# A change to a kernel

A Trainium2 kernel in Tile for eight cores. Each change is traced through the code before it is run; then its result is given, and at the end why.

## The inputs

From the reference program:

~~~python
D_MODEL = 1024
BATCH = 1
SEQ = 1024
DEPTH = 1
N_Q_HEADS = 16
N_KV_HEADS = 4
HEAD_DIM = 64
ROT_DIM = HEAD_DIM // 4
ROPE_THETA = 500000.0
WINDOW = 128
BLOCK = 128
CONV_DIM = D_MODEL
CONV_WIDTH = 31
D_FF = 4 * D_MODEL
N_BRANCH = 2
EPS = 1e-6
Q_W = N_Q_HEADS * HEAD_DIM
KV_W = N_KV_HEADS * HEAD_DIM
GATE_W = N_BRANCH * D_MODEL
IN_W = Q_W + 2 * KV_W + 2 * CONV_DIM + GATE_W
kernel_name = "hybrid_swa_sink_conformer_conv_gated_block"
_drawn_inputs = setup_float32
def setup_float32(seed: int = 0) -> dict:
    key = jax.random.key(0)
    ks = jax.random.split(key, 20)
    f32 = jnp.float32
    n = lambda k, shape, scale: jax.random.normal(k, shape, f32) * scale
    L = DEPTH
    return {
        "x": n(ks[0], (BATCH, SEQ, D_MODEL), 1.0),
        "norm1_g": 1.0 + n(ks[1], (L, D_MODEL), 0.02),
        "w_in": n(ks[2], (L, D_MODEL, IN_W), D_MODEL ** -0.5),
        "gate_b": n(ks[3], (L, GATE_W), 0.02),
        "q_norm_g": 1.0 + n(ks[4], (L, HEAD_DIM), 0.02),
        "k_norm_g": 1.0 + n(ks[5], (L, HEAD_DIM), 0.02),
        "sinks": n(ks[6], (L, N_Q_HEADS), 0.5),
        "w_attn_out": n(ks[7], (L, Q_W, D_MODEL), Q_W ** -0.5),
        "conv_w": n(ks[8], (L, CONV_WIDTH, CONV_DIM), CONV_WIDTH ** -0.5),
        "conv_b": n(ks[9], (L, CONV_DIM), 0.02),
        "conv_norm_g": 1.0 + n(ks[10], (L, CONV_DIM), 0.02),
        "conv_norm_b": n(ks[11], (L, CONV_DIM), 0.02),
        "w_conv_out": n(ks[12], (L, CONV_DIM, D_MODEL), CONV_DIM ** -0.5),
        "w_out": n(ks[13], (L, D_MODEL, D_MODEL), D_MODEL ** -0.5),
        "norm2_g": 1.0 + n(ks[14], (L, D_MODEL), 0.02),
        "w_up": n(ks[15], (L, D_MODEL, D_FF), D_MODEL ** -0.5),
        "w_down": n(ks[16], (L, D_FF, D_MODEL), D_FF ** -0.5),
    }
def setup_float32(seed=0):
    import zlib
    import numpy as np
    out = dict(_drawn_inputs(seed))
    spreads = {}
    factors = {'norm1_g': 6.23,
     'gate_b': 8.0,
     'q_norm_g': 8.0,
     'k_norm_g': 8.0,
     'sinks': 200.0,
     'conv_b': 15.528,
     'conv_norm_g': 79.833,
     'conv_norm_b': 76.433,
     'norm2_g': 8.784}
    for name, (base, spread) in spreads.items():
        noise = np.random.default_rng([zlib.crc32(name.encode()), seed]).standard_normal(out[name].shape)
        drawn = base * np.exp(spread * noise) if base else spread * noise
        out[name] = __import__('jax').numpy.asarray(drawn.astype(out[name].dtype))
    for name, factor in factors.items():
        out[name] = (out[name] * factor).astype(out[name].dtype)
    return out
def setup_inputs():
    return {k: jnp.asarray(v).astype(jnp.bfloat16) for k, v in setup_float32(0).items()}
~~~

## The kernel

This version passes the check below. Parts that the changes do not touch are left out, as marked.

~~~python
import functools
import numpy as np
import concourse.bass as bass
from concourse import mybir
from concourse.libnrt import (
    TRN2_NUM_CORES_PER_NODE,
    PhysicalAddress,
    get_dma_mask_from_physical,
    logical_to_physical_core_id,
)
from concourse.kernels.custom_comms.operand import DstId, remote_transfer
NODE = TRN2_NUM_CORES_PER_NODE
ALU = mybir.AluOpType
ACTF = mybir.ActivationFunctionType
BF = mybir.dt.bfloat16
F32 = mybir.dt.float32
I32 = mybir.dt.int32
EPS = 1e-6
SYNC = mybir.DependencyInfo(mybir.DependencyClass.Sync, mybir.DependencyReason.DATA)
NEG = -1.0e30
RING = 9
NARROW = (12, 13, 14, 15)
CHUNKS = (256, 256, 256, 256)
ALL8 = ("core_a", "core_b", "hbm")
def input_shard_spec():
    return {
        "x": (None, ALL8, None),
        "w_up": (None, None, "hbm"),
        "w_down": (None, "hbm", None),
    }
@functools.cache
def phys_map(par):
    return {
        logical_to_physical_core_id(lg, par, trn_type="TRN2"): lg for lg in range(NODE)
    }
@functools.cache
def inv_map(par):
    return {v: k for k, v in phys_map(par).items()}
def low_engines(mask, n):
    got = [e for e in range(16) if mask >> e & 1][:n]
    assert len(got) == n
    return sum(1 << e for e in got)
@functools.cache
def route(par, phys, r, n):
    lg = phys_map(par)[phys]
    pd = inv_map(par)[lg - lg % 8 + r]
    return pd, low_engines(get_dma_mask_from_physical(phys, pd), n)
@functools.cache
def n_arms():
    same = all(
        phys_map(0)[p] == phys_map(1)[p]
        and all(route(0, p, r, 8) == route(1, p, r, 8) for r in range(8))
        for p in range(NODE)
    )
    return NODE if same else 4 * NODE
def send(tc, cc, sem, src, dst_of, rank_of, n, arrivals=None):
    for arm in tc.SwitchCoreId([mybir.EngineType.Pool], n=n_arms()):
        rank = arm.logical % 8
        pd, mask = route(arm.node_id_4 & 1, arm.pa.phys, rank_of(rank), n)
        pa = PhysicalAddress.from_phys(pd)
        cc.remote_dma_fused(
            [
                remote_transfer(
                    dst_ids=[DstId(rid=pa.rid, pnc=pa.pnc)],
                    dma_engine_mask=mask,
                    remote_sem=sem.sem,
                    src=src,
                    dst=dst_of(rank),
                )
            ]
        )
        if arrivals is not None and rank == 0:
            cc.wait_inc(sem, arrivals[0], acquire=arrivals[1])
def rope_table():
    inv = 1.0 / (np.float32(500000.0) ** (np.arange(0, 16, 2, dtype=np.float32) / 16))
    pos = np.arange(1024, dtype=np.float32)
    ang = (pos[:, None] * inv[None, :].astype(np.float32)).astype(np.float32)
    c, s = np.cos(ang), np.sin(ang)
    t = np.zeros((8, 128, 34), np.float32)
    t[:, :, 0:16] = np.concatenate([c, c], 1).reshape(8, 128, 16)
    t[:, :, 16:32] = np.concatenate([-s, s], 1).reshape(8, 128, 16)
    t[1:, :, 32] = 1.0
    t[0, :, 33] = NEG
    return t
def bc(ap, shape):
    return ap.to_broadcast(shape)
def kernel(tc, ins, outs):
    nc = tc.nc
    ET = mybir.EngineType
    with (
        tc.sbuf_pool(name="cst", bufs=1) as cst,
        tc.sbuf_pool(name="wts", bufs=1) as wts,
        tc.sbuf_pool(name="act", bufs=1) as act,
        tc.psum_pool(name="psp", bufs=1) as psp,
        tc.manual_schedule(engines={ET.PE, ET.Activation, ET.DVE, ET.Pool}),
    ):
        emit(tc, nc, ins, outs[0][0], cst, wts, act, psp)
def emit(tc, nc, ins, out, cst, wts, act, psp):
    V, S, G, T = nc.vector, nc.scalar, nc.gpsimd, nc.tensor
    w_in = ins["w_in"][0].rearrange("(k p) f -> p k f", p=128)
    LNEXP, EXPTANH = "natural_log_exp_and_others", "exp_and_others"
    S.preload_act_table_set(LNEXP)
    def ps_f32(name):
        return psp.tile([128, 512], F32, name=name, tag="b", bufs=6)
    def ps_tr(name):
        return psp.tile([128, 8, 128], BF, name=name, tag="t", bufs=2)
    def flat(ap):
        return ap.rearrange("p i n -> p (i n)")
    x_sb = act.tile([128, 1024], BF, name="x_sb", tag="xs")
    nc.sync.dma_start(out=x_sb[:], in_=ins["x"][0])
    cvec = cst.tile([8, 5, 128], BF, name="cvec")
    def vec(i, nm, eng=G):
        eng.dma_start(
            out=cvec[:, i, :], in_=ins[nm][0].rearrange("(t p) -> t p", p=128)
        )
    vec(0, "norm1_g", nc.scalar)
    cw = cst.tile([32, 1024], BF, name="cw")
    V.memset(cw[:], 0.0)
    gqs = cst.tile([128, 64], BF, name="gqs")
    gks = cst.tile([128, 64], BF, name="gks")
    snk_b = cst.tile([128, 16], BF, name="snk_b")
    nc.scalar.dma_start(out=gks[:], in_=ins["k_norm_g"][0].partition_broadcast(128))
    ident = cst.tile([128, 128], BF, name="ident")
    warm = cst.tile([128, 128], BF, name="warm")
    V.memset(warm[:], 0.0)
    G.memset(ident[:], 1.0)
    G.affine_select(
        out=ident[:],
        in_=ident[:],
        compare_op=ALU.is_equal,
        fill=0.0,
# ... lines 132 to 135 left out
    hrecv = act.tile([128, 8, 32], BF, name="hrecv")
    kvr = act.tile([128, 772], BF, name="kvr")
    hTp = act.tile([128, 8, 128], BF, name="hTp")
    tgR = act.tile([128, 2, 4, 128], BF, name="tgR")
    hpart = act.tile([128, 8, 128], BF, name="hpart")
    prec = [act.tile([128, 512], BF, name=f"prec{c}") for c in range(2)]
    allo = [act.tile([128, 8, n], BF, name=f"allo{c}") for c, n in enumerate(CHUNKS)]
    glu = act.tile([128, 8, 164], BF, name="glu")
    with tc.collective(
        replica_groups=[list(range(8))],
        shared_outs=[hrecv[:], glu[:, 4:8, :], kvr[:], hpart[:], hTp[:], tgR[:]]
        + [p[:] for p in prec]
        + [a[:] for a in allo],
        sems=8 + len(CHUNKS),
    ) as cc:
        tab_d = nc.inline_tensor(rope_table(), name="rope_tab")
        tab = cst.tile([128, 34], F32, name="tab")
        pid = nc.gpsimd.partition_id()
        G.dma_start(
            out=tab[:],
            in_=tab_d[bass.ds(pid, 1), :, :].rearrange("a p f -> p (a f)"),
        )
        gbv = cst.tile([8, 128], BF, name="gbv")
        for b in range(2):
            G.dma_start(
                out=gbv[4 * b : 4 * b + 4, :],
                in_=ins["gate_b"][0, bass.ds(pid % 2 * 512 + b * 1024, 512)].rearrange(
                    "(t p) -> t p", p=128
                ),
            )
        sp_id = nc.sync.partition_id()
        sp_half = sp_id % 2 * 512
        in_flight = []
        def later(out, in_):
            return lambda: nc.sync.dma_start(out=out, in_=in_)
        small = [later(gqs[:], ins["q_norm_g"][0].partition_broadcast(128))]
        small.append(later(snk_b[:], ins["sinks"][0].partition_broadcast(128)))
        for i, nm in enumerate(("conv_b", "conv_norm_g", "conv_norm_b")):
            for a, o in enumerate((sp_half, 512 - sp_half)):
                src = ins[nm][0, bass.ds(o, 512)].rearrange("(t p) -> t p", p=128)
                small.append(later(cvec[4 * a : 4 * a + 4, 2 + i, :], src))
        src = ins["norm2_g"][0].rearrange("(t p) -> t p", p=128)
        small.append(later(cvec[:, 1, :], src))
        def queue(out, in_):
            d = nc.sync.dma_start(out=out, in_=in_)
            depth = 2 if len(in_flight) in NARROW else 3
            if len(in_flight) >= depth:
                tc.add_manual_dep(d.ins, in_flight[-depth].ins.name, SYNC)
            in_flight.append(d)
            if len(in_flight) > 2:
                for put in small[:2]:
                    put()
                del small[:2]
        def load(shape, name, src):
            w = wts.tile(shape, BF, name=name, tag="wa", bufs=RING)
            n = shape[1] // 2
            for a in range(2):
                queue(w[:, a * n : a * n + n, :], src[:, a * n : a * n + n, :])
            return w
        wg = []
        def load_gate(b, half):
            if not half:
                wg.append(
                    wts.tile([128, 8, 512], BF, name=f"wg{b}", tag="wa", bufs=RING)
                )
            c0 = 3584 + b * 1024 + half * 256
            queue(
                wg[b][:, :, half * 256 : half * 256 + 256],
                w_in[:, :, bass.ds(sp_half + c0, 256)],
            )
        wkv = load([128, 8, 512], "wkv", w_in[:, :, 1024:1536])
        for a, o in enumerate((sp_half, 512 - sp_half)):
            nc.sync.dma_start(
                out=cw[0:31, a * 512 : a * 512 + 512],
                in_=ins["conv_w"][0][:, bass.ds(o, 512)],
            )
        wq, wc = [], []
        for j in range(2):
            cs = slice(j * 512, (j + 1) * 512)
            wq.append(load([128, 8, 512], f"wq{j}", w_in[:, :, cs]))
            w = wts.tile([128, 8, 2, 256], BF, name=f"wc{j}", tag="wa", bufs=RING)
            for h in (1, 0):
                c0 = 1536 + h * 1024 + j * 256
                queue(w[:, :, h, :], w_in[:, :, bass.ds(sp_half + c0, 256)])
            wc.append(w)
        for b in range(2):
            for half in range(2):
                load_gate(b, half)
        mask = cst.tile([128, 256], F32, name="mask")
        G.memset(mask[:], 0.0)
        G.affine_select(
            out=mask[:, 0:128],
            in_=mask[:, 0:128],
            compare_op=ALU.is_ge,
# ... lines 230 to 234 left out
        G.affine_select(
            out=mask[:, 128:256],
            in_=mask[:, 128:256],
            compare_op=ALU.is_ge,
            fill=NEG,
            base=0,
            pattern=[[-1, 128]],
            channel_multiplier=1,
        )
        ones_d = cst.tile([128, 128], BF, name="ones_d")
        G.memset(ones_d[:], 1.0 / 1024)
        epst = cst.tile([128, 1], F32, name="epst")
        V.memset(epst[:], EPS)
        def rsqrt(o, i):
            S.activation(o, i, ACTF.Ln, bias=epst[:])
            S.activation(o, o, ACTF.Exp, scale=-0.5)
        kvo = act.tile([128, 772], BF, name="kvo")
        vo = kvo[:, 512:772].rearrange("p (h d) -> p h d", h=4)
        vr = kvr[:, 512:772].rearrange("p (h d) -> p h d", h=4)
        G.memset(vo[:, :, 64:65], 1.0)
        G.memset(glu[:, 0:4, 160:164], 0.0)
        gluP = act.tile([128, 4, 164], BF, name="gluP", tag="c3")
        G.memset(gluP[:, :, 0:32], 0.0)
        G.memset(gluP[:, :, 160:164], 0.0)
        def pair(r):
            return r ^ 1
        def after(r):
            return (r + 1) % 8
        def even(r):
            return r if r % 2 else (r + 2) % 8
        junk = act.tile([128, 1024], BF, name="n1_sq", tag="b2", bufs=3)
        ss1 = act.tile([128, 1], F32, name="ss1")
        rs1 = act.tile([128, 1], F32, name="rs1")
        S.activation(junk[:], x_sb[:], ACTF.Square, scale=1.0 / 32, accum_out=ss1[:])
        rsqrt(rs1[:], ss1[:])
        pw = psp.tile([128, 128], F32, name="pw", tag="t", bufs=2)
        def keep_warm(n):
            for _ in range(n):
                T.matmul(pw[:], lhsT=warm[:], rhs=warm[:], start=True, stop=True)
        keep_warm(24)
        ptx = psp.tile([128, 8, 128], BF, name="ptx", tag="b", bufs=6)
        for k in range(8):
            T.transpose(ptx[:, k, :], x_sb[:, k * 128 : (k + 1) * 128], ident[:])
        xT = act.tile([128, 8, 128], BF, name="xT")
        ptc = psp.tile([128, 8, 128], BF, name="ptc", tag="b", bufs=6)
        T.transpose(ptc[:, 0, 0:8], cvec[:, 0, :], ident[0:8, 0:8])
        cv = cst.tile([128, 6, 8], F32, name="cv")
        h_bf = act.tile([128, 1024], BF, name="h_bf", tag="b2", bufs=3)
        V.tensor_scalar(h_bf[:], x_sb[:], rs1[:], None, op0=ALU.mult)
        V.tensor_copy(cv[:, 0, :], ptc[:, 0, 0:8])
        hT = act.tile([128, 8, 128], BF, name="hT")
        pts = [ps_tr("pt_h0"), ps_tr("pt_h1")]
        for k in (0, 1, 2, 5, 6, 7, 3, 4):
            T.transpose(
                pts[k // 5][:, k, :], h_bf[:, k * 128 : (k + 1) * 128], ident[:]
            )
        V.tensor_tensor(
            hT[:, 0:5], pts[0][:, 0:5], bc(cv[:, 0, 0:5].unsqueeze(2), [128, 5, 128]),
            op=ALU.mult,
        )
        for k in range(5, 8):
            S.mul(hT[:, k, :], pts[1][:, k, :], cv[:, 0, k : k + 1])
        send(tc, cc, cc.sems[0], hT[:], lambda r: hTp[:], pair, 16)
        ptw = ps_tr("ptw")
        for i in range(8):
            T.transpose(
                ptw[:, i, 0:32], cw[:, i * 128 : (i + 1) * 128], ident[0:32, 0:32]
            )
        wT = cst.tile([128, 8, 32], F32, name="wT")
        S.mul(wT[:], ptw[:, :, 0:32], 0.5)
        i4 = cst.tile([128, 32], BF, name="i4")
        with nc.allow_low_precision("0/1 sum"):
            V.tensor_reduce(
                out=i4[:],
                in_=ident[:].rearrange("p (t c) -> p c t", t=4),
                axis=mybir.AxisListType.X,
                op=ALU.add,
            )
        w4 = cst.tile([128, 8, 4, 8], F32, name="w4")
        for t in range(4):
# ... lines 315 to 318 left out
                )
        d4 = wts.tile([128, 8, 32, 32], BF, name="d4", tag="d4")
        def taps(i, eng):
            eng.tensor_tensor(
                d4[:, i],
                bc(w4[:, i].rearrange("p q g -> p (q g)").unsqueeze(2), [128, 32, 32]),
                bc(i4[:].unsqueeze(1), [128, 32, 32]),
                op=ALU.mult,
            )
        for i in range(2, 4):
            taps(i, G)
        def proj(name, w):
            p = ps_f32(name)
            for k in range(8):
                T.matmul(
                    p[:],
                    lhsT=hT[:, k, :],
                    rhs=w[:, k, :],
                    start=(k == 0),
                    stop=(k == 7),
                )
            return p
        gqk = cst.tile([128, 20, 64], F32, name="gqk")
        V.tensor_copy(gqk[:, 16:20, :], bc(gks[:].unsqueeze(1), [128, 4, 64]))
        pkv = proj("pkv", wkv)
        T.transpose(ptc[:, 5, 0:8], gbv[:], ident[0:8, 0:8])
        qkf = act.tile([128, 20, 64], F32, name="qkf", tag="w5", bufs=2)
        qks = act.tile([128, 20, 64], F32, name="qks", tag="w5", bufs=2)
        qkb = act.tile([128, 20, 64], BF, name="qkb", tag="c1")
        ssq = act.tile([128, 20], F32, name="ssq")
        rsq = act.tile([128, 20], F32, name="rsq")
        ra = act.tile([128, 20, 16], F32, name="ra")
        rb = act.tile([128, 20, 16], F32, name="rb")
        kd = act.tile([128, 4, 2, 64], BF, name="kd")
        qT = act.tile([128, 8, 128], BF, name="qT")
        def qk_sq(p, h0, n):
            hs = slice(h0, h0 + n)
            pv = p[:, 0 : n * 64].rearrange("p (h d) -> p h d", d=64)
            S.activation(qks[:, hs, :], pv, ACTF.Square, scale=0.125)
        def qk_rms(p, h0, n):
            hs = slice(h0, h0 + n)
            V.reduce_sum(out=ssq[:, hs], in_=qks[:, hs, :], axis=mybir.AxisListType.X)
            rsqrt(rsq[:, hs], ssq[:, hs])
        def qk_scale(p, h0, n):
            hs = slice(h0, h0 + n)
            pv = p[:, 0 : n * 64].rearrange("p (h d) -> p h d", d=64)
            V.tensor_tensor(
                qkf[:, hs, :], pv, bc(rsq[:, hs].unsqueeze(2), [128, n, 64]), op=ALU.mult
            )
        def qk_rope(h0, n, E, parts=(0, 1)):
            for part in parts:
                (rope_a, rope_b)[part](slice(h0, h0 + n), n, E)
        def rope_a(hs, n, E):
            E.tensor_tensor(
                ra[:, hs, :], qkf[:, hs, 0:16], gqk[:, hs, 0:16], op=ALU.mult
            )
            E.tensor_tensor(qkb[:, hs, :], qkf[:, hs, :], gqk[:, hs, :], op=ALU.mult)
        def rope_b(hs, n, E):
            for a in range(2):
                E.tensor_tensor(
                    rb[:, hs, a * 8 : a * 8 + 8],
                    ra[:, hs, 8 - a * 8 : 16 - a * 8],
                    bc(tab[:, 16 + a * 8 : 24 + a * 8].unsqueeze(1), [128, n, 8]),
                    op=ALU.mult,
                )
            E.tensor_tensor(
                ra[:, hs, :],
                ra[:, hs, :],
                bc(tab[:, 0:16].unsqueeze(1), [128, n, 16]),
                op=ALU.mult,
            )
            E.tensor_tensor(qkb[:, hs, 0:16], ra[:, hs, :], rb[:, hs, :], op=ALU.add)
        snk = cst.tile([128, 16], F32, name="snk")
        tgO = act.tile([128, 2, 4, 128], BF, name="tgO")
        tgP = act.tile([128, 2, 4, 128], BF, name="tgP", tag="c2")
        def gates_mm(b, src, name, p=None, tiles=range(4)):
            p = p or ps_f32(f"pgt{name}{b}")
            for i in tiles:
                for k in range(8):
                    T.matmul(
                        p[:, i * 128 : (i + 1) * 128],
                        lhsT=wg[b][:, k, i * 128 : (i + 1) * 128],
                        rhs=src[:, k, :],
                        start=(k == 0),
                        stop=(k == 7),
                    )
            return p
        def gates_act(b, p, dst, tiles=range(4)):
            for i in tiles:
                S.activation(
                    dst[:, b, i, :],
                    p[:, i * 128 : (i + 1) * 128],
                    ACTF.Tanh,
                    bias=cv[:, 5, 4 * b + i : 4 * b + i + 1],
                    scale=0.5,
                )
        hsend = act.tile([128, 8, 32], BF, name="hsend")
        x4 = act.tile([128, 8, 4, 160], BF, name="x4", tag="x4")
        def conv_mm(c, src, name, p=None, hs=(1, 0)):
            p = p or ps_f32(f"pc{name}{c}")
            for h in hs:
                for i in range(2):
                    for k in range(8):
                        T.matmul(
                            p[:, h * 256 + i * 128 : h * 256 + (i + 1) * 128],
                            lhsT=wc[c][:, k, h, i * 128 : (i + 1) * 128],
                            rhs=src[:, k, :],
                            start=(k == 0),
                            stop=(k == 7),
                        )
            return p
        def conv_sig(name, p):
            sg = act.tile([128, 256], F32, name=f"sg{name}", tag="f2", bufs=4)
            S.activation(sg[:], p[:, 256:512], ACTF.Tanh, scale=0.5)
            return sg
        def conv_glu(dst, c, p, sg):
            V.scalar_tensor_tensor(
                dst[:, 2 * c : 2 * c + 2, 32:160],
                sg[:].rearrange("p (i n) -> p i n", i=2),
                1.0,
                p[:, 0:256].rearrange("p (i n) -> p i n", i=2),
                op0=ALU.add,
                op1=ALU.mult,
            )
        def spread(ts, lo, hi):
            v, s, g = V.tensor_copy, S.copy, G.tensor_copy
            on = ((v, v, v, v), (v, v, v, v), (s, s, s, g), (v, v, g, g))
            for t in range(4):
                for q in range(4):
                    a, b = max(lo - t, 0), min(hi - t, 160)
                    on[t][q](
                        x4[32 * t : 32 * t + 32, ts, q, a:b],
                        glu[32 * q : 32 * q + 32, ts, a + t : b + t],
                    )
        mx = act.tile([128, 16], F32, name="mx")
        ngm = act.tile([128, 16], F32, name="ngm")
        esk = act.tile([128, 16], F32, name="esk")
        den = act.tile([128, 16], F32, name="den")
        at = act.tile([128, 1024], BF, name="at", tag="b2", bufs=3)
        def scores_mm(g):
            pe, po = ps_f32(f"pse{g}"), ps_f32(f"pso{g}")
            for part, kk in ((1, kvo), (0, kvr)):
                for j in range(4):
                    h = 4 * g + j
                    rows = slice(64 * (j % 2), 64 * (j % 2) + 64)
                    p = po if j % 2 else pe
                    o = (j // 2) * 256 + part * 128
                    T.matmul(
                        p[:, o : o + 128],
                        lhsT=qT[rows, h // 2, :],
                        rhs=kk[rows, g * 128 : g * 128 + 128],
                        start=True,
                        stop=True,
                    )
            return pe, po
        def softmax(g, pe, po):
            sm, pb = softmax_v(g, pe, po)
            softmax_s(g, sm, pb)
            return pb
        def softmax_v(g, pe, po, mid=None):
            gs = slice(4 * g, 4 * g + 4)
            sm = act.tile([128, 4, 256], F32, name=f"sm{g}", tag="sm", bufs=2)
            pb = act.tile([128, 4, 256], BF, name=f"pb{g}", tag="pb", bufs=2)
            for j in range(4):
                if mid and j == 2:
                    mid()
                h = 4 * g + j
                p = po if j % 2 else pe
                o = (j // 2) * 256
                V.tensor_tensor_reduce(
                    sm[:, j, :],
                    p[:, o : o + 256],
                    mask[:],
                    1.0,
                    -3.0e38,
                    op0=ALU.add,
                    op1=ALU.max,
                    accum_out=mx[:, h : h + 1],
                )
            V.tensor_tensor(mx[:, gs], mx[:, gs], snk[:, gs], op=ALU.max)
            V.tensor_scalar(ngm[:, gs], mx[:, gs], -1.0, None, op0=ALU.mult)
            V.tensor_tensor(esk[:, gs], snk[:, gs], mx[:, gs], op=ALU.subtract)
            return sm, pb
        def softmax_s(g, sm, pb, heads=range(4)):
            gs = slice(4 * g, 4 * g + 4)
            for j in heads:
                h = 4 * g + j
                S.activation(pb[:, j, :], sm[:, j, :], ACTF.Exp, bias=ngm[:, h : h + 1])
            if 3 in heads:
                S.activation(esk[:, gs], esk[:, gs], ACTF.Exp)
        def probs_t(g, pb):
            pt = ps_tr(f"pt_p{g}")
            for j in range(4):
                for b in range(2):
                    T.transpose(
                        pt[:, 2 * j + b, :], pb[:, j, b * 128 : b * 128 + 128], ident[:]
                    )
            pT = act.tile([128, 8, 128], BF, name=f"pT{g}", tag="pT", bufs=2)
            V.tensor_copy(pT[:], pt[:])
            return pT
        def pv_mm(g, pT):
            pv = ps_f32(f"pv{g}")
            pvv = pv[:, 0:260].rearrange("p (h d) -> p h d", h=4)
            for j in range(4):
                for b, vv in ((0, vr), (1, vo)):
                    T.matmul(
                        pvv[:, j, :],
                        lhsT=pT[:, 2 * j + b, :],
                        rhs=vv[:, g, :],
                        start=(b == 0),
                        stop=(b == 1),
                    )
            return pvv
        def pv_out(g, pvv):
            gs = slice(4 * g, 4 * g + 4)
            V.tensor_tensor(den[:, gs], pvv[:, :, 64], esk[:, gs], op=ALU.add)
            V.reciprocal(den[:, gs], den[:, gs])
            V.tensor_tensor(
                at[:, g * 256 : g * 256 + 256].rearrange("p (h d) -> p h d", h=4),
                pvv[:, :, 0:64],
                bc(den[:, gs].unsqueeze(2), [128, 4, 64]),
                op=ALU.mult,
            )
        atT = act.tile([128, 8, 128], BF, name="atT", tag="c1")
        def at_trans(half):
            pt = ps_tr(f"pt_a{half}")
            for k in range(4 * half, 4 * half + 4):
                T.transpose(pt[:, k, :], at[:, k * 128 : (k + 1) * 128], ident[:])
            hf = slice(4 * half, 4 * half + 4)
            V.tensor_copy(atT[:, hf, :], pt[:, hf, :])
        y_bf = act.tile([128, 8, 128], BF, name="y_bf", tag="c3")
        y2 = act.tile([128, 8, 128], BF, name="y2", tag="b2", bufs=3)
        def q_trans(h0):
            pt = ps_tr(f"pt_q{h0}")
            for j in range(4):
                T.transpose(
                    pt[:, j, :],
                    qkb[:, h0 + 2 * j : h0 + 2 * j + 2, :].rearrange("p h d -> p (h d)"),
                    ident[:],
                )
            V.tensor_copy(qT[:, h0 // 2 : h0 // 2 + 4, :], pt[:, 0:4, :])
        def conv_square(half):
            hf = slice(half * 4, half * 4 + 4)
            V.tensor_tensor(y2[:, hf], y_bf[:, hf], y_bf[:, hf], op=ALU.mult)
        def conv_evac(half, py):
            for ii in range(4):
                i = half * 4 + ii
                S.activation(
                    y_bf[:, i, :],
                    py[:, ii * 128 : ii * 128 + 128],
                    ACTF.Identity,
                    bias=cv[:, 2, i : i + 1],
                )
        def conv_half(half, py=None, tiles=range(4), between=None):
            py = py or ps_f32(f"py{half}")
            for ii in tiles:
# ... lines 575 to 588 left out
        mu = act.tile([128, 128], F32, name="mu")
        var = act.tile([128, 128], F32, name="var")
        rstd = act.tile([128, 128], F32, name="rstd")
        yn = act.tile([128, 8, 128], F32, name="yn", tag="w5", bufs=2)
        zh = act.tile([128, 8, 128], F32, name="zh", tag="w5", bufs=2)
        th = act.tile([128, 8, 128], BF, name="th", tag="b2", bufs=3)
        yc = act.tile([128, 8, 128], BF, name="yc")
        def ln_stats():
# ... lines 597 to 606 left out
            V.tensor_copy(mu[:], pst[:, 0:128])
            V.tensor_tensor(var[:], mu[:], mu[:], op=ALU.mult)
            V.tensor_tensor(var[:], pst[:, 128:256], var[:], op=ALU.subtract)
            V.tensor_scalar(var[:], var[:], 0.0, None, op0=ALU.max)
            rsqrt(rstd[:], var[:])
            for h, E in enumerate((V, G)):
                hf = slice(h * 4, h * 4 + 4)
                E.tensor_tensor(
                    yn[:, hf],
# ... lines 616 to 619 left out
        def ln_scale(h, E):
            hf = slice(h * 4, h * 4 + 4)
            E.tensor_tensor(
                yn[:, hf], yn[:, hf], bc(rstd[:].unsqueeze(1), [128, 4, 128]), op=ALU.mult
            )
        def ln_b(tiles, E):
            for i in tiles:
                g, b = cv[:, 3, i : i + 1], cv[:, 4, i : i + 1]
                E.tensor_scalar(zh[:, i], yn[:, i], g, b, op0=ALU.mult, op1=ALU.add)
        def ln_c(hf):
            V.scalar_tensor_tensor(
                yc[:, hf], th[:, hf], 1.0, zh[:, hf], op0=ALU.add, op1=ALU.mult
            )
        qk_sq(pkv, 16, 4)
        qk_rms(pkv, 16, 4)
        V.tensor_scalar(cv[:, 5, :], ptc[:, 5, 0:8], 0.5, None, op0=ALU.mult)
        S.copy(vo[:, :, 0:64], pkv[:, 256:512].rearrange("p (h d) -> p h d", h=4))
        pq0 = proj("pq0", wq[0])
        qk_scale(pkv, 16, 4)
        qk_rope(16, 4, V)
        for a in range(2):
            V.tensor_copy(kd[:, :, a, :], qkb[:, 16:20, :])
        qk_sq(pq0, 0, 8)
        S.copy(xT[:], ptx[:])
        cc.wait_inc(cc.sems[0], 16, acquire=[hTp[:]])
        pco0 = conv_mm(0, hT, "o", hs=(1,))
        pt = ps_tr("pt_k")
        for g in range(4):
            T.transpose(pt[:, g, :], kd[:, g].rearrange("p a d -> p (a d)"), ident[:])
        S.copy(kvo[:, 0:512], flat(pt[:, 0:4, :]))
        send(tc, cc, cc.sems[1], kvo[:], lambda r: kvr[:], after, 8)
        pcp0 = conv_mm(0, hTp, "p", hs=(1,))
        V.tensor_scalar(
            gqk[:, 0:16, :],
            bc(gqs[:].unsqueeze(1), [128, 16, 64]),
            0.125,
            None,
            op0=ALU.mult,
        )
        qk_rms(pq0, 0, 8)
        taps(0, V)
        conv_mm(0, hT, "o", pco0, (0,))
        S.preload_act_table_set(EXPTANH)
        sgo = conv_sig("o0", pco0)
        conv_mm(0, hTp, "p", pcp0, (0,))
        sgp = conv_sig("p0", pcp0)
        S.preload_act_table_set(LNEXP)
        for i in range(1, 5):
            T.transpose(ptc[:, i, 0:8], cvec[:, i, :], ident[0:8, 0:8])
        qk_scale(pq0, 0, 8)
        qk_rope(0, 8, V)
        for i in (4, 5, 1):
            taps(i, G)
        conv_glu(glu, 0, pco0, sgo)
        conv_glu(gluP, 0, pcp0, sgp)
        spread(slice(0, 2), 32, 164)
        V.tensor_copy(cv[:, 1:3, :], ptc[:, 1:3, 0:8])
        V.tensor_scalar(cv[:, 3:5, :], ptc[:, 3:5, 0:8], 0.5, None, op0=ALU.mult)
        V.tensor_copy(snk[:], snk_b[:])
        V.tensor_scalar(
            mask[:, 0:128], mask[:, 0:128], tab[:, 33:34], None, op0=ALU.add
        )
        pq1 = proj("pq1", wq[1])
        q_trans(0)
        pcp1 = conv_mm(1, hTp, "p", hs=(1,))
        qk_sq(pq1, 8, 8)
        qk_rms(pq1, 8, 8)
        S.preload_act_table_set(EXPTANH)
        cc.wait_inc(cc.sems[1], 8, acquire=[kvr[:]])
        s0 = scores_mm(0)
        b0 = softmax_v(0, *s0)
        qk_scale(pq1, 8, 8)
        qk_rope(8, 8, G, (0,))
        s1 = scores_mm(1)
        conv_mm(1, hTp, "p", pcp1, (0,))
        softmax_s(0, *b0, range(2))
        sgp = conv_sig("p1", pcp1)
        softmax_s(0, *b0, range(2, 4))
        def partner_glu():
            conv_glu(gluP, 1, pcp1, sgp)
            V.tensor_copy(hsend[:, 0:4], gluP[:, :, 128:160])
        b1 = softmax_v(1, *s1, partner_glu)
        send(tc, cc, cc.sems[11], gluP[:], lambda r: glu[:, 4:8, :], pair, 16)
        send(tc, cc, cc.sems[2], hsend[:, 0:4], lambda r: hrecv[:, 0:4], even, 8)
        pco1 = conv_mm(1, hT, "o")
        sgo = conv_sig("o1", pco1)
        conv_glu(glu, 1, pco1, sgo)
        V.tensor_copy(hsend[:, 4:8], glu[:, 0:4, 128:160])
        qk_rope(8, 8, G, (1,))
        send(tc, cc, cc.sems[2], hsend[:, 4:8], lambda r: hrecv[:, 4:8], after, 8)
        softmax_s(1, *b1)
        pT0 = probs_t(0, b0[1])
        pgo0 = gates_mm(0, hT, "o")
        spread(slice(2, 4), 32, 164)
        v0 = pv_mm(0, pT0)
        q_trans(8)
        pgp0 = gates_mm(0, hTp, "p")
        cc.wait_inc(cc.sems[11], 16, acquire=[glu[:, 4:8, :]])
        spread(slice(4, 8), 32, 164)
        s2 = scores_mm(2)
        gates_act(0, pgo0, tgO)
        cc.wait_inc(cc.sems[2], 16, acquire=[hrecv[:]])
        V.tensor_scalar(glu[:, :, 0:32], hrecv[:], tab[:, 32:33], None, op0=ALU.mult)
        spread(slice(0, 8), 0, 32)
        taps(6, G)
        pT1 = probs_t(1, b1[1])
        pgp1 = gates_mm(1, hTp, "p")
        b2 = softmax_v(2, *s2)
        gates_act(0, pgp0, tgP)
        gates_act(1, pgp1, tgP)
        send(tc, cc, cc.sems[3], tgP[:], lambda r: tgR[:], pair, 16)
        gxT = act.tile([128, 8, 128], BF, name="gxT", tag="xs")
        G.tensor_tensor(
            gxT[:], xT[:], bc(cv[:, 1, :].unsqueeze(2), [128, 8, 128]), op=ALU.mult
        )
        softmax_s(2, *b2)
        pv_out(0, v0)
        py0 = conv_half(0, tiles=range(1))
        v1 = pv_mm(1, pT1)
        s3 = scores_mm(3)
        pv_out(1, v1)
        b3 = softmax_v(3, *s3)
        taps(7, V)
        conv_half(0, py0, range(1, 4))
        conv_evac(0, py0)
        softmax_s(3, *b3)
        S.preload_act_table_set(LNEXP)
        pT2 = probs_t(2, b2[1])
        conv_square(0)
        cg2 = cst.tile([128, 8], F32, name="cg2")
        V.tensor_scalar(cg2[:], cv[:, 1, :], 0.5, None, op0=ALU.mult)
        py1 = conv_half(1, tiles=range(1))
        pgo1 = gates_mm(1, hT, "o", tiles=range(1))
        conv_half(1, py1, tiles=range(1, 2))
        pT3 = probs_t(3, b3[1])
# ... lines 755 to 760 left out
        conv_square(1)
        gates_mm(1, hT, "o", pgo1, tiles=range(1, 2))
        at_trans(0)
        at_trans(1)
        ln_stats()
        gates_mm(1, hT, "o", pgo1, tiles=range(2, 4))
        S.preload_act_table_set(EXPTANH)
        ln_scale(1, G)
        ln_scale(0, V)
        ln_b(range(4), V)
        ln_b(range(6, 8), G)
        ln_b(range(4, 6), V)
        for hf in (slice(0, 2), slice(2, 4), slice(4, 6), slice(6, 8)):
            S.activation(th[:, hf], zh[:, hf], ACTF.Tanh)
        gates_act(1, pgo1, tgO)
        for hf in (slice(0, 4), slice(4, 6), slice(6, 8)):
            ln_c(hf)
        def sq_w(nm):
            src = ins[nm][0].rearrange("(k p) f -> p k f", p=128)
            return [
                load([128, 8, 512], f"{nm}{j}", src[:, :, bass.ds(o, 512)])
                for j, o in enumerate((sp_half, 512 - sp_half))
            ]
        wao = sq_w("w_attn_out")
        wco = []
        for j, o in enumerate((sp_half, 512 - sp_half)):
            w = wts.tile([128, 8, 512], BF, name=f"wco{j}", tag="wa", bufs=RING)
            for a, r in enumerate((sp_half, 512 - sp_half)):
                src = ins["w_conv_out"][0][bass.ds(r, 512), bass.ds(o, 512)]
                queue(
                    w[:, 4 * a : 4 * a + 4, :],
                    src.rearrange("(k p) f -> p k f", p=128),
                )
            wco.append(w)
        wo = []
        for j in range(2):
            w = wts.tile([128, 8, 512], BF, name=f"wo{j}", tag="wa", bufs=RING)
            for a, o in enumerate((sp_half, 512 - sp_half)):
                queue(
                    w[:, 4 * a : 4 * a + 4, :],
                    ins["w_out"][0][bass.ds(o, 512), j * 512 : j * 512 + 512].rearrange(
                        "(k p) f -> p k f", p=128
                    ),
                )
            wo.append(w)
        wu_src = ins["w_up"][0].rearrange("(k p) f -> p k f", p=128)
        wu = [
            load([128, 8, 512], f"wu{j}", wu_src[:, :, j * 512 : (j + 1) * 512])
            for j in range(4)
        ]
        wd_src = ins["w_down"][0].rearrange("(k p) f -> p k f", p=128)
        wd8 = wts.tile([128, 8, 1024], BF, name="wd8", tag="d4")
        for j in range(4):
            queue(wd8[:, 2 * j : 2 * j + 2, :], wd_src[:, 2 * j : 2 * j + 2, :])
        wdt = [
            load([128, 4, 1024], f"wd{j}", wd_src[:, 8 + 4 * j : 12 + 4 * j, :])
            for j in range(2)
        ]
        def wd_k(k, cs):
            if k >= 8:
                return wdt[k // 4 - 2][:, k % 4, cs]
            return wd8[:, k, cs]
        mrg = act.tile([128, 8, 128], BF, name="mrg", tag="b2", bufs=3)
        def branch_mm(br, j, p, tiles, ks=range(8), c0=0):
            w, src = ((wao, atT), (wco, yc))[br]
            for n, i in enumerate(tiles):
                for k in ks:
                    T.matmul(
                        p[:, c0 + n * 128 : c0 + n * 128 + 128],
                        lhsT=w[j][:, k, i * 128 : (i + 1) * 128],
                        rhs=src[:, k, :],
                        start=(k == 0),
                        stop=(k == 7),
                    )
        def branch_gate(br, j, p, a, n):
            mt = act.tile([128, n * 128], F32, name=f"m{br}{j}{a}", tag="f2", bufs=4)
            V.scalar_tensor_tensor(
                mt[:],
                flat((tgR if j else tgO)[:, br, a : a + n]),
                1.0,
                p[:, 0 : n * 128],
                op0=ALU.add,
                op1=ALU.mult,
            )
            return mt
# ... lines 846 to 850 left out
        for h in range(3):
            branch_mm(1, h // 2, pcs[h], (h % 2 * 2,), range(4))
        cc.wait_inc(cc.sems[3], 16, acquire=[tgR[:]])
        ma.append(branch_gate(0, 1, pas[1], 0, 4))
        for h in range(4):
# ... lines 856 to 865 left out
        x1 = act.tile([128, 1024], F32, name="x1", tag="w5", bufs=2)
        x1T = act.tile([128, 8, 128], BF, name="x1T", tag="b2", bufs=3)
        ss2 = act.tile([128, 1], F32, name="ss2")
        rs2 = act.tile([128, 1], F32, name="rs2")
        junk = act.tile([128, 1024], BF, name="junk2", tag="b2", bufs=3)
        hown = act.tile([128, 8, 128], BF, name="hown", tag="c2")
        po = [ps_f32(f"po{j}") for j in range(5)]
        def wo_mm(i, ks):
            o = i // 5 * 128
            for k in ks:
                T.matmul(
                    po[i % 5][:, o : o + 128],
                    lhsT=wo[i // 4][:, k, i % 4 * 128 : i % 4 * 128 + 128],
                    rhs=mrg[:, k, :],
                    start=(k == 0),
                    stop=(k == 7),
                )
        def h_own(i):
            o = i // 5 * 128
            V.scalar_tensor_tensor(
                hown[:, i, :],
                po[i % 5][:, o : o + 128],
                cg2[:, i : i + 1],
                gxT[:, i, :],
                op0=ALU.mult,
                op1=ALU.add,
            )
        def x1_t(j):
            n = 2 if j < 3 else 1
            two = slice(j, j + 6 if n > 1 else j + 1, 5)
            V.scalar_tensor_tensor(
                x1T[:, two],
                po[j][:, 0 : n * 128].rearrange("p (i n) -> p i n", i=n),
                0.5,
                xT[:, two],
                op0=ALU.mult,
                op1=ALU.add,
            )
# ... lines 904 to 916 left out
        def x1_own():
            pt = ps_tr("pt_x1")
            for k in range(8):
                T.transpose(pt[:, k, :], x1T[:, k, :], ident[:])
            S.activation(
                junk[:], flat(pt[:]), ACTF.Square, scale=1.0 / 32, accum_out=ss2[:]
            )
            V.tensor_scalar(rs2[:], ss2[:], EPS, None, op0=ALU.add)
            V.reciprocal(rs2[:], rs2[:])
            return flat(pt[:])
        u_all = act.tile([128, 2, 16, 128], BF, name="u_all", tag="x4")
        def up_mm(p, j, i, ks, hh):
            for k in ks:
                T.matmul(
                    p[:, i * 128 : (i + 1) * 128],
                    lhsT=wu[j][:, k, i * 128 : (i + 1) * 128],
                    rhs=hh[:, k, :],
                    start=(k == 0),
                    stop=(k == 7),
                )
        for ui, hh in enumerate((hown, hpart)):
            if ui == 1:
                cc.wait_inc(cc.sems[4], 16, acquire=[hpart[:]])
                ps = [None] * 4
            else:
# ... lines 942 to 945 left out
            for j in range(4):
# ... lines 947 to 949 left out
                ur = act.tile([128, 512], F32, name=f"ur{ui}{j}", tag="f2", bufs=4)
# ... lines 951 to 956 left out
        psend = act.tile([128, 2, 512], BF, name="psend", tag="c3")
# ... lines 958 to 978 left out
        c0 = 0
        for c, n in enumerate(CHUNKS):
# ... lines 981 to 990 left out
            if c0 % 512 == 0:
                h = c0 // 512
                cc.wait_inc(cc.sems[5 + h], 16, acquire=[prec[h][:]])
                c2 = slice(c0, c0 + 512)
                V.scalar_tensor_tensor(
                    x1[:, c2], prec[h][:], rs2[:], px1[:, c2], op0=ALU.mult, op1=ALU.add
                )
            o = act.tile([128, n], BF, name=f"o{c}")
# ... lines 999 to 1015 left out
~~~

## The check

Each version is built for the chip and then run in the instruction-level simulator with its race detector on. The run must end, and the outputs must be finite and agree with the reference within bounds. A version can fail by a data race, a semaphore race, a deadlock, NaN or inf, wrong values, a read of memory that it has not written, or a refusal by the build. The simulator fills memory that was never written with NaN and refuses most reads of bytes that still belong to an earlier tile. Tile gives a tile its slot at its first write; tiles of one tag take their slots in the order in which the code first writes them, while other ready work may be reordered; a deadlock over slots is found when the kernel is built. The race detector takes semaphore waits and drains, with what follows from them, as order. Queue order serves between TensorE's matmuls and transposes, except in the row-tile case below; on another engine it does not order a compute instruction's write after an earlier compute instruction's read, whatever the distance. It also counts as data races, when nothing orders them, two engines on one PSUM bank and 32-partition quadrant, reads included; two matmuls from different row tiles of one tiling mode into one bank and quadrant; and two Pool instructions in which different Q7 cores both read or both write the same 16 partitions, the cores being counted from each operand's start partition. A wait on an engine's compute instruction covers its earlier compute instructions. Most reads of SBUF or PSUM bytes last written under another tensor's name are refused, padding included.

## Change 1, to the kernel above

~~~diff
--- before.py
+++ after.py
@@ -19,7 +19,7 @@
 SYNC = mybir.DependencyInfo(mybir.DependencyClass.Sync, mybir.DependencyReason.DATA)
 NEG = -1.0e30
 RING = 9
-NARROW = (12, 13, 14, 15)
+NARROW = (9, 10, 11, 12)
 CHUNKS = (256, 256, 256, 256)
 ALL8 = ("core_a", "core_b", "hbm")
 def input_shard_spec():
@@ -203,21 +203,22 @@
                 wg[b][:, :, half * 256 : half * 256 + 256],
                 w_in[:, :, bass.ds(sp_half + c0, 256)],
             )
-        wkv = load([128, 8, 512], "wkv", w_in[:, :, 1024:1536])
+        def load_conv(j):
+            w = wts.tile([128, 8, 2, 256], BF, name=f"wc{j}", tag="wa", bufs=RING)
+            for h in (1, 0):
+                c0 = 1536 + h * 1024 + j * 256
+                queue(w[:, :, h, :], w_in[:, :, bass.ds(sp_half + c0, 256)])
+            return w
+        wc = [load_conv(0)]
         for a, o in enumerate((sp_half, 512 - sp_half)):
             nc.sync.dma_start(
                 out=cw[0:31, a * 512 : a * 512 + 512],
                 in_=ins["conv_w"][0][:, bass.ds(o, 512)],
             )
-        wq, wc = [], []
-        for j in range(2):
-            cs = slice(j * 512, (j + 1) * 512)
-            wq.append(load([128, 8, 512], f"wq{j}", w_in[:, :, cs]))
-            w = wts.tile([128, 8, 2, 256], BF, name=f"wc{j}", tag="wa", bufs=RING)
-            for h in (1, 0):
-                c0 = 1536 + h * 1024 + j * 256
-                queue(w[:, :, h, :], w_in[:, :, bass.ds(sp_half + c0, 256)])
-            wc.append(w)
+        wkv = load([128, 8, 512], "wkv", w_in[:, :, 1024:1536])
+        wq = [load([128, 8, 512], "wq0", w_in[:, :, 0:512])]
+        wc.append(load_conv(1))
+        wq.append(load([128, 8, 512], "wq1", w_in[:, :, 512:1024]))
         for b in range(2):
             for half in range(2):
                 load_gate(b, half)
@@ -241,6 +242,8 @@
             pattern=[[-1, 128]],
             channel_multiplier=1,
         )
+        mhalf = cst.tile([128, 8], F32, name="mhalf")
+        G.memset(mhalf[:], -0.5)
         ones_d = cst.tile([128, 128], BF, name="ones_d")
         G.memset(ones_d[:], 1.0 / 1024)
         epst = cst.tile([128, 1], F32, name="epst")
@@ -302,6 +305,7 @@
             )
         wT = cst.tile([128, 8, 32], F32, name="wT")
         S.mul(wT[:], ptw[:, :, 0:32], 0.5)
+        S.preload_act_table_set(EXPTANH)
         i4 = cst.tile([128, 32], BF, name="i4")
         with nc.allow_low_precision("0/1 sum"):
             V.tensor_reduce(
@@ -325,8 +329,7 @@
                 bc(i4[:].unsqueeze(1), [128, 32, 32]),
                 op=ALU.mult,
             )
-        for i in range(2, 4):
-            taps(i, G)
+        taps(2, G)
         def proj(name, w):
             p = ps_f32(name)
             for k in range(8):
@@ -340,8 +343,6 @@
             return p
         gqk = cst.tile([128, 20, 64], F32, name="gqk")
         V.tensor_copy(gqk[:, 16:20, :], bc(gks[:].unsqueeze(1), [128, 4, 64]))
-        pkv = proj("pkv", wkv)
-        T.transpose(ptc[:, 5, 0:8], gbv[:], ident[0:8, 0:8])
         qkf = act.tile([128, 20, 64], F32, name="qkf", tag="w5", bufs=2)
         qks = act.tile([128, 20, 64], F32, name="qks", tag="w5", bufs=2)
         qkb = act.tile([128, 20, 64], BF, name="qkb", tag="c1")
@@ -358,7 +359,8 @@
         def qk_rms(p, h0, n):
             hs = slice(h0, h0 + n)
             V.reduce_sum(out=ssq[:, hs], in_=qks[:, hs, :], axis=mybir.AxisListType.X)
-            rsqrt(rsq[:, hs], ssq[:, hs])
+            V.tensor_scalar(rsq[:, hs], ssq[:, hs], EPS, None, op0=ALU.add)
+            G.tensor_tensor(rsq[:, hs], rsq[:, hs], mhalf[:, 0:n], op=ALU.pow)
         def qk_scale(p, h0, n):
             hs = slice(h0, h0 + n)
             pv = p[:, 0 : n * 64].rearrange("p (h d) -> p h d", d=64)
@@ -630,25 +632,26 @@
             V.scalar_tensor_tensor(
                 yc[:, hf], th[:, hf], 1.0, zh[:, hf], op0=ALU.add, op1=ALU.mult
             )
+        pco0 = conv_mm(0, hT, "o")
+        sgo = conv_sig("o0", pco0)
+        conv_glu(glu, 0, pco0, sgo)
+        spread(slice(0, 2), 32, 164)
+        pkv = proj("pkv", wkv)
+        T.transpose(ptc[:, 5, 0:8], gbv[:], ident[0:8, 0:8])
         qk_sq(pkv, 16, 4)
         qk_rms(pkv, 16, 4)
+        taps(3, G)
         V.tensor_scalar(cv[:, 5, :], ptc[:, 5, 0:8], 0.5, None, op0=ALU.mult)
         S.copy(vo[:, :, 0:64], pkv[:, 256:512].rearrange("p (h d) -> p h d", h=4))
-        pq0 = proj("pq0", wq[0])
+        cc.wait_inc(cc.sems[0], 16, acquire=[hTp[:]])
+        pcp0 = conv_mm(0, hTp, "p")
+        S.copy(xT[:], ptx[:])
+        sgp = conv_sig("p0", pcp0)
         qk_scale(pkv, 16, 4)
         qk_rope(16, 4, V)
         for a in range(2):
             V.tensor_copy(kd[:, :, a, :], qkb[:, 16:20, :])
-        qk_sq(pq0, 0, 8)
-        S.copy(xT[:], ptx[:])
-        cc.wait_inc(cc.sems[0], 16, acquire=[hTp[:]])
-        pco0 = conv_mm(0, hT, "o", hs=(1,))
-        pt = ps_tr("pt_k")
-        for g in range(4):
-            T.transpose(pt[:, g, :], kd[:, g].rearrange("p a d -> p (a d)"), ident[:])
-        S.copy(kvo[:, 0:512], flat(pt[:, 0:4, :]))
-        send(tc, cc, cc.sems[1], kvo[:], lambda r: kvr[:], after, 8)
-        pcp0 = conv_mm(0, hTp, "p", hs=(1,))
+        conv_glu(gluP, 0, pcp0, sgp)
         V.tensor_scalar(
             gqk[:, 0:16, :],
             bc(gqs[:].unsqueeze(1), [128, 16, 64]),
@@ -656,78 +659,75 @@
             None,
             op0=ALU.mult,
         )
-        qk_rms(pq0, 0, 8)
-        taps(0, V)
-        conv_mm(0, hT, "o", pco0, (0,))
-        S.preload_act_table_set(EXPTANH)
-        sgo = conv_sig("o0", pco0)
-        conv_mm(0, hTp, "p", pcp0, (0,))
-        sgp = conv_sig("p0", pcp0)
-        S.preload_act_table_set(LNEXP)
+        taps(4, G)
+        pq0 = proj("pq0", wq[0])
+        qk_sq(pq0, 0, 8)
+        pt = ps_tr("pt_k")
+        for g in range(4):
+            T.transpose(pt[:, g, :], kd[:, g].rearrange("p a d -> p (a d)"), ident[:])
+        S.copy(kvo[:, 0:512], flat(pt[:, 0:4, :]))
+        send(tc, cc, cc.sems[1], kvo[:], lambda r: kvr[:], after, 8)
         for i in range(1, 5):
             T.transpose(ptc[:, i, 0:8], cvec[:, i, :], ident[0:8, 0:8])
+        qk_rms(pq0, 0, 8)
+        V.tensor_copy(cv[:, 1:3, :], ptc[:, 1:3, 0:8])
+        V.tensor_scalar(cv[:, 3:5, :], ptc[:, 3:5, 0:8], 0.5, None, op0=ALU.mult)
+        taps(5, G)
+        pcp1 = conv_mm(1, hTp, "p", hs=(1,))
+        pco1 = conv_mm(1, hT, "o", hs=(1,))
         qk_scale(pq0, 0, 8)
         qk_rope(0, 8, V)
-        for i in (4, 5, 1):
-            taps(i, G)
-        conv_glu(glu, 0, pco0, sgo)
-        conv_glu(gluP, 0, pcp0, sgp)
-        spread(slice(0, 2), 32, 164)
-        V.tensor_copy(cv[:, 1:3, :], ptc[:, 1:3, 0:8])
-        V.tensor_scalar(cv[:, 3:5, :], ptc[:, 3:5, 0:8], 0.5, None, op0=ALU.mult)
+        conv_mm(1, hTp, "p", pcp1, (0,))
+        sgp = conv_sig("p1", pcp1)
+        conv_glu(gluP, 1, pcp1, sgp)
+        V.tensor_copy(hsend[:, 0:4], gluP[:, :, 128:160])
+        send(tc, cc, cc.sems[11], gluP[:], lambda r: glu[:, 4:8, :], pair, 16)
+        send(tc, cc, cc.sems[2], hsend[:, 0:4], lambda r: hrecv[:, 0:4], even, 8)
+        conv_mm(1, hT, "o", pco1, (0,))
+        sgo = conv_sig("o1", pco1)
+        q_trans(0)
+        conv_glu(glu, 1, pco1, sgo)
+        V.tensor_copy(hsend[:, 4:8], glu[:, 0:4, 128:160])
+        send(tc, cc, cc.sems[2], hsend[:, 4:8], lambda r: hrecv[:, 4:8], after, 8)
         V.tensor_copy(snk[:], snk_b[:])
         V.tensor_scalar(
             mask[:, 0:128], mask[:, 0:128], tab[:, 33:34], None, op0=ALU.add
         )
-        pq1 = proj("pq1", wq[1])
-        q_trans(0)
-        pcp1 = conv_mm(1, hTp, "p", hs=(1,))
-        qk_sq(pq1, 8, 8)
-        qk_rms(pq1, 8, 8)
-        S.preload_act_table_set(EXPTANH)
         cc.wait_inc(cc.sems[1], 8, acquire=[kvr[:]])
         s0 = scores_mm(0)
+        s1 = scores_mm(1)
         b0 = softmax_v(0, *s0)
-        qk_scale(pq1, 8, 8)
-        qk_rope(8, 8, G, (0,))
-        s1 = scores_mm(1)
-        conv_mm(1, hTp, "p", pcp1, (0,))
-        softmax_s(0, *b0, range(2))
-        sgp = conv_sig("p1", pcp1)
-        softmax_s(0, *b0, range(2, 4))
-        def partner_glu():
-            conv_glu(gluP, 1, pcp1, sgp)
-            V.tensor_copy(hsend[:, 0:4], gluP[:, :, 128:160])
-        b1 = softmax_v(1, *s1, partner_glu)
-        send(tc, cc, cc.sems[11], gluP[:], lambda r: glu[:, 4:8, :], pair, 16)
-        send(tc, cc, cc.sems[2], hsend[:, 0:4], lambda r: hrecv[:, 0:4], even, 8)
-        pco1 = conv_mm(1, hT, "o")
-        sgo = conv_sig("o1", pco1)
-        conv_glu(glu, 1, pco1, sgo)
-        V.tensor_copy(hsend[:, 4:8], glu[:, 0:4, 128:160])
-        qk_rope(8, 8, G, (1,))
-        send(tc, cc, cc.sems[2], hsend[:, 4:8], lambda r: hrecv[:, 4:8], after, 8)
+        softmax_s(0, *b0)
+        pq1 = proj("pq1", wq[1])
+        qk_sq(pq1, 8, 8)
+        spread(slice(2, 4), 32, 164)
+        qk_rms(pq1, 8, 8)
+        def mid():
+            qk_scale(pq1, 8, 8)
+            qk_rope(8, 8, G)
+        b1 = softmax_v(1, *s1, mid)
         softmax_s(1, *b1)
+        taps(1, G)
+        pgo0 = gates_mm(0, hT, "o")
         pT0 = probs_t(0, b0[1])
-        pgo0 = gates_mm(0, hT, "o")
-        spread(slice(2, 4), 32, 164)
+        pgp0 = gates_mm(0, hTp, "p")
         v0 = pv_mm(0, pT0)
-        q_trans(8)
-        pgp0 = gates_mm(0, hTp, "p")
+        gates_act(0, pgo0, tgO)
         cc.wait_inc(cc.sems[11], 16, acquire=[glu[:, 4:8, :]])
-        spread(slice(4, 8), 32, 164)
-        s2 = scores_mm(2)
-        gates_act(0, pgo0, tgO)
         cc.wait_inc(cc.sems[2], 16, acquire=[hrecv[:]])
         V.tensor_scalar(glu[:, :, 0:32], hrecv[:], tab[:, 32:33], None, op0=ALU.mult)
         spread(slice(0, 8), 0, 32)
-        taps(6, G)
+        taps(0, V)
         pT1 = probs_t(1, b1[1])
+        q_trans(8)
+        s2 = scores_mm(2)
         pgp1 = gates_mm(1, hTp, "p")
+        gates_act(0, pgp0, tgP)
+        spread(slice(4, 8), 32, 164)
         b2 = softmax_v(2, *s2)
-        gates_act(0, pgp0, tgP)
         gates_act(1, pgp1, tgP)
         send(tc, cc, cc.sems[3], tgP[:], lambda r: tgR[:], pair, 16)
+        taps(6, G)
         gxT = act.tile([128, 8, 128], BF, name="gxT", tag="xs")
         G.tensor_tensor(
             gxT[:], xT[:], bc(cv[:, 1, :].unsqueeze(2), [128, 8, 128]), op=ALU.mult
~~~

### Trace

1. The hunks, in order.
- `NARROW` becomes (9, 10, 11, 12): a depth per index of `in_flight`.
- Weight loads reorder to wc0, wkv, wq0, wc1, wq1, wg0, wg1 (tag "wa", 9 slots), with `load_conv` as a helper.
- New `mhalf` [128,8] F32, filled on Pool.
- EXPTANH is preloaded after `wT`; three later preloads go.
- `taps(2, G)` stays early; taps 3, 4, 5, 1 move on Pool, tap 0 on V, tap 6 later.
- `pkv` and the `ptc[:, 5]` transpose move behind `pco0`.
- `qk_rms` uses a V add and a Pool `pow` on `rsq`, instead of Ln and Exp.
- The middle is reordered: conv 0 and 1 earlier, `s0` and `s1` before `pq1`, `q_trans(8)` after `probs_t(1)`, `spread(slice(4, 8), …)` after the halo. It touches PSUM tags b (6) and t (2), and sems 0, 1, 2, 11.

2. Loads. There are 2+2+2+2+2+4 = 14 queue calls, indices 0..13, as before. Index 9 depends on entry 7, index 12 on entry 10, and index 13 (depth 3) on entry 10; all point backward, so no cycle. Ring: wao0 and wao1 take slots 8 and 9; wco0 then needs wkv free, wco1 needs wc0 (last read `conv_mm(0, hTp, "p")`), wo0 wq0, wo1 wc1, wu0 wq1. Every one of those readers is in the front half and waits on no later weight. `wc` and `wq` are still lists indexed 0 and 1.

3. Is the new `pow` fed and legal? `mhalf` is filled by `G.memset(mhalf[:], -0.5)` before any `qk_rms`; `mhalf[:, 0:n]` has n = 4 or 8, matching `rsq[:, hs]`. All operands are F32 in SBUF at partition 0, so Pool touches no PSUM. The value is (mean square + EPS)^-0.5, the same as exp(-0.5 ln(v+EPS)), with a positive base. The Trainium skill does not say which ALU ops Pool's tensor_tensor accepts; this remains the one unproved operand. The V add, the Pool `pow` and V's `qk_scale` meet on `rsq`, and Tile draws the waits from those accesses. `mhalf` adds 32 bytes per partition.

4. Activation tables. The first `rsqrt` (Ln) runs under LNEXP, before the new `S.preload_act_table_set(EXPTANH)`. After it come Square, Copy, Tanh, Exp and Identity. The only remaining `rsqrt` in the printed code is in `ln_stats`, which follows the kept `S.preload_act_table_set(LNEXP)` after `softmax_s(3, *b3)`. The Trainium skill puts exp and tanh together in `exp_and_others`. Square is not named there, but the kept `x1_own` uses Square after the last EXPTANH preload (some lines between are left out). No Ln is left under EXPTANH.

5. PSUM tag b, in PE order: ptx 1, ptc 2, pco0 3, pkv 4, pcp0 5, pq0 6. The seventh, pcp1, needs one free: pco0 is freed by `conv_glu(glu, 0, pco0, sgo)`, ptx by `S.copy(xT[:], ptx[:])`, and pkv by `qk_scale(pkv, 16, 4)` and the vo copy. All stand earlier on S and V. Then pco1. At s0 and s1 the live set is pcp1, pco1 and four score banks: 6, once pq0 goes by `qk_scale(pq0, 0, 8)` and ptc by the two cv copies. pq1 needs pcp1 free, by `conv_glu(gluP, 1, …)`; pgo0 needs pco1 free, by `conv_glu(glu, 1, …)`; both stand before `softmax_v(0, *s0)` on V.
 pgp0 and pv0 take the two banks of s0, freed by `softmax_v(0)`. Then pse2 and pso2 join pgo0, pgp0 and pv0: five. pgp1 is the sixth; s1's banks and pq1 went in `softmax_v(1, *s1, mid)`, on which pv0 already waited through pT0. py0 then takes a bank freed by a `gates_act(0, …)`. No allocation waits on a later instruction.

6. Could the engines wait in a circle around `mid`? V stops at j = 2 for `qk_scale(pq1)`, which needs Pool's `pow`, which needs V's earlier reduce and add, S's `qk_sq(pq1, 8, 8)` and PE's pq1. S before it has only `softmax_s(0)`, fed by `softmax_v(0)`; Pool before it has the three sends, the kvr wait and the Pool copies of `spread(slice(2, 4), …)`. None needs V past `mid`. The earlier link: V's `qk_scale(pq0)` needs the Pool `pow` behind the kvo send, which needs kd, earlier on V; the cv copies need the ptc transposes behind `pt_k`, fed by kd too. It closes.

7. Tag t: ptw, pt_k, pt_q0, pt_p0, pt_p1, pt_q8. pt_q8 needs pt_p0 freed by the pT0 copy, which V issues first. V then copies pT1 and qT in PE's order. SBUF tags: f2 is first written in the order o0, p0, p1, o1, so 4 of 4; sm and pb go 0, 1, 2 with `softmax_s(0)` and `probs_t(0)` ahead of the third. Closed.

8. Data order. `q_trans(0)` gives qT 0:4 before s0 (qT 0,1) and s1 (2,3). `q_trans(8)` gives 4:8 before s2, after `qk_rope(8, 8, G)` in `mid`. gqk 0:16 is written before `qk_rope(0, 8, V)`; cv 5 before any `gates_act`; cv 1 before gxT; mask and snk before `softmax_v(0)`.
 Row tiles: `pe` takes rows 0-63, `po` rows 64-127, in separate banks, with s0 and s1 in four banks; a reused bank is separated by V's read.

9. Sends. Is any wait ahead of its send? sems[0] is sent before its wait; sems[1] is sent, then 11, 2, 2, then the kvr wait; 11 and 2 are waited after. The sems[1] send needs nothing remote that cannot arrive, and the sends on 11 and 2 need only the partner's hTp, waited earlier. sems[2] gets 8 + 8 and the wait is for 16; 11 gets 16. No wait sits at a partial count.

10. Does the earlier gluP arrival collide? It writes glu[:, 4:8, :] including columns 0:32. Local accesses before the wait use only tiles 0:4: `G.memset(glu[:, 0:4, 160:164], 0.0)`, `spread(slice(0, 2))`, `spread(slice(2, 4))`, `conv_glu(glu, …)` and the copy into `hsend[:, 4:8]`. The halo `V.tensor_scalar(glu[:, :, 0:32], …)` follows both waits, so zeros cannot land over it.
 The late `spread(slice(4, 8), 32, 164)` reads columns 32..162 and writes x4 from 32-t; the halo spread writes the columns below 32-t. These are disjoint and complete. For tiles 0:4, columns 160:164 come from `G.memset(glu[:, 0:4, 160:164], 0.0)`; for 4:8 they come with gluP's memset.

11. Taps. 2, 3, 4, 5, 1 on Pool, 0 on V, 6 on Pool and 7 on V cover 0..7. 0 precedes `conv_half(0, tiles=range(1))`; 1, 2, 3 precede `conv_half(0, py0, range(1, 4))`; 4 to 7 precede half 1. conv_half is partly left out, but it is unchanged. The Pool copies in `spread` start at 64 and 96 on glu and x4; the early memset of glu is a tracked write-then-read.

12. Weighing. No fault was met. The riskiest new access is Pool's `pow` on `rsq`, read by V's `qk_scale`; its bytes and order close on `G.tensor_tensor(rsq[:, hs], rsq[:, hs], mhalf[:, 0:n], op=ALU.pow)` with the tracked dependencies. Remaining doubt is a build refusal of that op. The forecast is a pass.

Verdict before the run: it passes the check (chance of passing: 86 in 100).

### Result

The version passed the check.

## Why change 1 passed

A near version failed with a data race:

~~~text
concourse.bass_interp.WorkerRaceCondition: Worker process crashed during simulation: 1 (exit code 1), 3 (exit code 1), 8 (exit code 1)
Worker 1 raised bass_rust.RaceCondition: Multi-core race on glu_135: prior op issued by core 1, current op issued by core 0 (detected on core 0)
WRITE(glu_135) without proper synchronization with prior op WRITE(glu_135) that updates collective_11_88 to 16, but this WRITE only waited on collective_11_88 >= 0.
[cut]
~~~

From that version to this one:

~~~diff
--- before.py
+++ after.py
@@ -714,4 +714,5 @@
         v0 = pv_mm(0, pT0)
         gates_act(0, pgo0, tgO)
+        cc.wait_inc(cc.sems[11], 16, acquire=[glu[:, 4:8, :]])
         cc.wait_inc(cc.sems[2], 16, acquire=[hrecv[:]])
         V.tensor_scalar(glu[:, :, 0:32], hrecv[:], tab[:, 32:33], None, op0=ALU.mult)
@@ -723,5 +724,4 @@
         pgp1 = gates_mm(1, hTp, "p")
         gates_act(0, pgp0, tgP)
-        cc.wait_inc(cc.sems[11], 16, acquire=[glu[:, 4:8, :]])
         spread(slice(4, 8), 32, 164)
         b2 = softmax_v(2, *s2)
~~~

The place that could most easily break is the halo write into `glu`. The partner core pushes its whole `gluP`, columns 0:32 included, into `glu[:, 4:8, :]`. Locally, `V.tensor_scalar(glu[:, :, 0:32], hrecv[:], …)` writes columns 0:32 of all eight tiles. These are two writes from two cores to the same bytes. Without order, the zeros of `gluP` could replace the halo.

What orders them is `cc.wait_inc(cc.sems[11], 16, acquire=[glu[:, 4:8, :]])` standing before that write. On `cc.sems` and without `block_collective`, `wait_inc` only declares a coming count: later accesses of the acquired buffer wait for it, earlier ones do not. The change moves `spread(slice(4, 8), 32, 164)` far down, past the halo write, yet leaves the declaration above.

The near version moved the declaration down with the spread. The halo write then carried no wait on that semaphore, and the message says so: a WRITE of `glu` by core 0 against core 1's WRITE that brings the semaphore to 16, "only waited on collective_11_88 >= 0". The message names the tensor and not the instruction; it is the halo write, the only write of `glu` that the code issues between the declaration's two places. The rule comes from the declared meaning of `wait_inc`, the code and the message.

On a chip. No chip run of this version is shown, and a pass in the simulator leaves that open.

The trace in hindsight. The forecast was right. Step 10 decided it: it found the partner's columns 0:32 meeting the halo write, and closed on both waits standing first.

Step 6 is false in "the kvr wait" as something Pool has before it: this `wait_inc`, without `block_collective`, executes nothing on Pool; later accesses of `kvr` wait. The circle argument holds without it. Step 9's list is true as the order of the calls in the code, but it is not an order of blocking waits.

The pass settles step 3's doubt for the build and simulator: Pool's `pow` was accepted. Step 11 leans on the left-out conv_half, step 4 on left-out lines.

To carry over. When a reordering moves the first read of a remotely written buffer, check that the `wait_inc` acquiring it still stands before every local write into those bytes, not only before the moved read.
